# A change to a kernel

A Trainium2 kernel in Tile. Each change is traced through the code before it is run; then its result is given, and at the end why.

## The inputs

From the reference program:

~~~python
D_MODEL = 1024
BATCH = 1
SEQ = 1024
DEPTH = 1
N_HEADS_A = 4
HEAD_DIM_A = 64
W_A = N_HEADS_A * 2 * HEAD_DIM_A
N_HEADS_B = 4
HEAD_DIM_B = D_MODEL // 8
W_B = N_HEADS_B * HEAD_DIM_B
CONV_W = 4
Q_BLOCK = 128
MLSTM_CHUNK = 64
EPS = 1e-6
N_IN = 4 * W_A + 5 * W_B + 2 * N_HEADS_B + 2 * D_MODEL
kernel_name = "hybrid_diffattn_mlstm_gated_merge"
_drawn_inputs = setup_inputs
def setup_inputs(seed: int = 0) -> dict:
    key = jax.random.key(seed)
    ks = jax.random.split(key, 14)
    nrm = jax.random.normal
    x = nrm(ks[0], (BATCH, SEQ, D_MODEL), jnp.float32)
    norm_pre = 1.0 + 0.05 * nrm(ks[1], (DEPTH, D_MODEL), jnp.float32)
    norm_post = 1.0 + 0.05 * nrm(ks[2], (DEPTH, D_MODEL), jnp.float32)
    w_in = nrm(ks[3], (DEPTH, D_MODEL, N_IN), jnp.float32) * D_MODEL ** -0.5
    b_i = 0.1 * nrm(ks[4], (DEPTH, N_HEADS_B), jnp.float32)
    b_f = jnp.linspace(3.0, 6.0, N_HEADS_B, dtype=jnp.float32)[None, :] + 0.01 * nrm(ks[5], (DEPTH, N_HEADS_B), jnp.float32)
    b_if = jnp.concatenate([b_i, b_f], axis=-1)
    conv_qk = nrm(ks[6], (DEPTH, CONV_W, 2 * W_B), jnp.float32) * CONV_W ** -0.5
    lambda_qk = 0.1 * nrm(ks[7], (DEPTH, 4, HEAD_DIM_A), jnp.float32)
    norm_a = 1.0 + 0.05 * nrm(ks[8], (DEPTH, W_A), jnp.float32)
    norm_b = 1.0 + 0.05 * nrm(ks[9], (DEPTH, W_B), jnp.float32)
    w_a = nrm(ks[10], (DEPTH, W_A, D_MODEL), jnp.float32) * W_A ** -0.5
    w_b = nrm(ks[11], (DEPTH, W_B, D_MODEL), jnp.float32) * W_B ** -0.5
    w_out = nrm(ks[12], (DEPTH, D_MODEL, D_MODEL), jnp.float32) * D_MODEL ** -0.5
    return {"x": x, "norm_pre": norm_pre, "norm_post": norm_post, "w_in": w_in,
            "b_if": b_if, "conv_qk": conv_qk, "lambda_qk": lambda_qk,
            "norm_a": norm_a, "norm_b": norm_b, "w_a": w_a, "w_b": w_b, "w_out": w_out}
def setup_inputs(seed=0):
    import zlib
    import numpy as np
    out = dict(_drawn_inputs(seed))
    spreads = {}
    factors = {}
    for name, (base, spread) in spreads.items():
        noise = np.random.default_rng([zlib.crc32(name.encode()), seed]).standard_normal(out[name].shape)
        drawn = base * np.exp(spread * noise) if base else spread * noise
        out[name] = __import__('jax').numpy.asarray(drawn.astype(out[name].dtype))
    for name, factor in factors.items():
        out[name] = (out[name] * factor).astype(out[name].dtype)
    return out
~~~

## The kernel

This version passes the check below. Parts that the changes do not touch are left out, as marked.

~~~python
import math
from contextlib import ExitStack
import concourse.bass as bass
import concourse.tile as tile
from concourse import mybir
from concourse._compat import with_exitstack
from concourse.masks import make_identity
F32 = mybir.dt.float32
F32R = mybir.dt.float32r
AF = mybir.ActivationFunctionType
ALU = mybir.AluOpType
PSUM = bass.MemoryType.PSUM
DRAM = bass.MemoryType.DRAM
P = 128
S = 1024
D = 1024
KT = D // P
NT = S // P
EPS = 1e-6
LAM_INIT = 0.8 - 0.6 * math.exp(-0.3 * 0)
NEG = -1.0e30
QA, KA, VA, ZA = 0, 512, 1024, 1536
QB, KB, VB, OB, ZB = 2048, 2560, 3072, 3584, 4096
GATES, GA, GB = 4608, 4616, 5640
NG = 8
CW = 264
@with_exitstack
def kernel_body(
    ctx: ExitStack,
    tc: tile.TileContext,
    x: bass.AP,
    norm_pre: bass.AP,
    norm_post: bass.AP,
    w_in: bass.AP,
    b_if: bass.AP,
    conv_qk: bass.AP,
    lambda_qk: bass.AP,
    norm_a: bass.AP,
    norm_b: bass.AP,
    w_a: bass.AP,
    w_b: bass.AP,
    w_out: bass.AP,
    out: bass.AP,
):
# ... lines 45 to 54 stand in the diff
    ps_m = ctx.enter_context(tc.tile_pool(name="ps_m", bufs=3, space=PSUM))
    w_in_v = w_in[0].rearrange("(k p) n -> p k n", p=P)
    w_a_v = w_a[0].rearrange("(k p) n -> p k n", p=P)
    w_b_v = w_b[0].rearrange("(k p) n -> p k n", p=P)
    w_out_v = w_out[0].rearrange("(k p) n -> p k n", p=P)
    def acc(name):
# ... lines 61 to 73 stand in the diff
    def load_cols(name, view, c0, nk=KT):
        return load_split(
            name, [P, nk, P], [(lambda r: r, view[:, :, c0 : c0 + P])]
# ... lines 77 to 89 stand in the diff
        ks = slice(half * 4, half * 4 + 4)
# ... lines 91 to 115 stand in the diff
    bif = cp.tile([P, NG], F32, name="bif")
    nc.sync.dma_start(bif, b_if[0].partition_broadcast(P))
    nc.sync.dma_start(
        lqk, lambda_qk[0].rearrange("a b -> (a b)").partition_broadcast(P)
    )
    mhalf = cp.tile([P, 8], F32, name="mhalf")
    nc.gpsimd.memset(mhalf, -0.5)
    ones = cp.tile([P, P], F32, name="ones")
    nc.gpsimd.memset(ones, 1.0)
    tri = cp.tile([P, P], F32, name="tri")
    nc.gpsimd.affine_select(
        out=tri, in_=ones, pattern=[[1, P]], compare_op=ALU.is_ge, fill=0.0,
        base=0, channel_multiplier=-1,
    )
    mask = cp.tile([P, P], F32, name="mask")
    nc.gpsimd.memset(mask, 0.0)
    nc.gpsimd.affine_select(
        out=mask, in_=mask, pattern=[[1, P]], compare_op=ALU.is_ge, fill=NEG,
        base=0, channel_multiplier=-1,
# ... lines 135 to 148 stand in the diff
                nc.tensor.transpose(
                    out=pt[:, j * P : (j + 1) * P],
# ... lines 151 to 202 stand in the diff
    nc.vector.tensor_scalar(cols[:, 0:32], pc[:, 0:32], 0.5, None, ALU.mult)
    nc.vector.tensor_scalar(cols[:, 32:36], pc[:, 32:36], 0.5 * (1.0 - LAM_INIT), None, ALU.mult)
    nc.vector.tensor_scalar(cols[:, 36:40], pc[:, 36:40], 0.5, None, ALU.mult)
    lam_s = cp.tile([P, 4], F32, name="lam_s")
    neglam = cp.tile([P, 1], F32, name="neglam")
    for i in range(2):
        nc.vector.tensor_tensor_reduce(
            out=lj, in0=lqk[:, i * 128 : i * 128 + 64], in1=lqk[:, i * 128 + 64 : i * 128 + 128],
            scale=1.0, scalar=0.0, op0=ALU.mult, op1=ALU.add, accum_out=lam_s[:, i : i + 1],
        )
    nc.scalar.activation(lam_s[:, 2:4], lam_s[:, 0:2], AF.Exp)
    nc.vector.tensor_sub(neglam, lam_s[:, 3:4], lam_s[:, 2:3])
    nc.vector.tensor_scalar(neglam, neglam, -LAM_INIT, None, ALU.add)
    ig = gt[:, 0:4, :].rearrange("p h c -> p (h c)")
    fg = gt[:, 4:8, :].rearrange("p h c -> p (h c)")
    def g32(name, n=32):
        return cp.tile([P, n], F32, name=name)
    ga_abs, ga_y, ga_w, ga_c, lf = (g32(f"gs{i}") for i in range(5))
    nc.vector.scalar_tensor_tensor(out=ga_abs, in0=fg, scalar=-1.0, in1=fg, op0=ALU.mult, op1=ALU.max)
    nc.scalar.activation(ga_y, ga_abs, AF.Exp, scale=-1.0)
    nc.vector.tensor_scalar(ga_w, ga_y, 1.0, None, ALU.add)
    nc.scalar.activation(lf, ga_w, AF.Ln)
    nc.vector.tensor_scalar(ga_c, ga_w, -1.0, None, ALU.add)
    nc.vector.tensor_sub(ga_c, ga_y, ga_c)
    nc.vector.tensor_add(lf, lf, ga_c)
    nc.vector.scalar_tensor_tensor(out=lf, in0=fg, scalar=0.0, in1=lf, op0=ALU.min, op1=ALU.subtract)
    pb = misc("gcum")
    nc.tensor.matmul(pb[:, 0:32], tri, lf, start=True, stop=True)
    nc.tensor.matmul(pb[:, 32:64], ones, lf, start=True, stop=True)
    bb = g32("bb", 64)
    nc.vector.tensor_copy(bb, pb[:, 0:64])
    b_c, bL = bb[:, 0:32], bb[:, 32:64]
    u_c = g32("u_c")
    nc.vector.tensor_sub(u_c, ig, b_c)
    pu = misc("uT")
    nc.tensor.transpose(out=pu[0:32, 0:P], in_=u_c, identity=ident)
    nc.vector.tensor_copy(uT, pu[0:32, 0:P])
    nc.vector.tensor_tensor_scan(
        out=muT[:, 0:P], data0=uT, data1=uT, initial=-3.0e38, op0=ALU.max, op1=ALU.max
    )
    nc.vector.tensor_copy(muT[:, P : 2 * P], muT[:, P - 1 : P].to_broadcast([32, P]))
    pm = misc("mu")
    nc.tensor.transpose(out=pm[:, 0:32], in_=muT[:, 0:P], identity=ident[0:32, 0:32])
    nc.tensor.matmul(pm[:, 32:64], muT[:, P : 2 * P], ident[0:32, 0:32], start=True, stop=True)
    mend, mprev, bLmu = g32("mend"), g32("mprev"), g32("bLmu")
    nc.vector.tensor_add(bLmu, bL, pm[:, 32:64])
    for h in range(4):
        hs = slice(h * 8, h * 8 + 8)
        nc.vector.tensor_tensor_scan(
            out=mend[:, hs], data0=bL[:, hs], data1=bLmu[:, hs], initial=0.0,
            op0=ALU.add, op1=ALU.max,
# ... lines 254 to 258 left out
    gw = g32("gw", 64)
    gexp = g32("gexp", 96)
    g_c, wi_c = gw[:, 0:32], gw[:, 32:64]
    em_c, wk_c, dec_c = gexp[:, 0:32], gexp[:, 32:64], gexp[:, 64:96]
    nc.vector.tensor_tensor(g_c, mprev, pm[:, 0:32], ALU.max)
    nc.vector.tensor_sub(wi_c, mprev, g_c)
    nc.scalar.activation(wi_c, wi_c, AF.Exp)
    nc.vector.scalar_tensor_tensor(out=em_c, in0=b_c, scalar=-1.0, in1=g_c, op0=ALU.mult, op1=ALU.subtract)
    nc.vector.tensor_sub(dec_c, bL, mend)
    nc.vector.tensor_add(wk_c, u_c, dec_c)
    nc.vector.tensor_add(dec_c, dec_c, mprev)
    nc.scalar.activation(gexp, gexp, AF.Exp)
    nc.vector.tensor_scalar(wk_c, wk_c, P ** -0.5, None, ALU.mult)
    pg = misc("gwT")
    nc.tensor.transpose(out=pg[0:64, 0:P], in_=gw, identity=ident)
# ... lines 274 to 337 stand in the diff
        for i, pad in enumerate(pads):
            blk = h + 4 * i
            cv = tp.tile([P, S], F32, tag="CD"[i], name=f"cv{i}_{h}")
            nc.vector.tensor_scalar(cv, pad[:, 0:S], cols[:, blk : blk + 1], None, ALU.mult)
            for t in range(1, 4):
                nc.vector.scalar_tensor_tensor(
                    out=cv, in0=pad[:, t : t + S], scalar=cols[:, t * 8 + blk : t * 8 + blk + 1],
                    in1=cv, op0=ALU.mult, op1=ALU.add,
                )
            th = tp.tile([P, S], F32, tag="E", name=f"th{i}_{h}")
            nc.scalar.activation(th, cv, AF.Tanh)
            nc.vector.scalar_tensor_tensor(
                out=cv, in0=th, scalar=1.0, in1=cv, op0=ALU.add, op1=ALU.mult
            )
            qk.append(cv)
        qc, kc = qk
        dt_ = tp.tile([P, NT, P], F32, tag="F", name=f"dt_{h}")
# ... lines 355 to 358 left out
        qi = tp.tile([P, S], F32, tag="G", name=f"qi_{h}")
# ... lines 360 to 362 left out
        nc.vector.tensor_sub(dt_, mask.unsqueeze(1).to_broadcast([P, NT, P]), dt_)
        nc.gpsimd.tensor_mul(qi, qi, qc)
        raw = tp.tile([P, NT, P + 1], F32, tag="H", name=f"raw_{h}")
        stb = sp.tile([P, 4, NT], F32, tag="stb", name=f"stb_{h}")
        cn = None
        v_h, so_h = vb[h // 2], so[h // 2]
        for c in range(NT):
            hc = h * 8 + c
            cs = slice(c * P, (c + 1) * P)
            nc.scalar.activation(dt_[:, c], dt_[:, c], AF.Exp, bias=u_c[:, hc : hc + 1])
            pst = misc("sT")
            nc.tensor.matmul(pst[:, 0:P], kc[:, cs], qc[:, cs], start=True, stop=True)
            sm = sp.tile([P, P], F32, tag="sm", name="sm")
            nc.vector.scalar_tensor_tensor(
                out=sm, in0=pst[:, 0:P], scalar=P ** -0.5, in1=dt_[:, c], op0=ALU.mult, op1=ALU.mult
            )
            pn = misc("num")
# ... lines 380 to 382 left out
            nc.vector.scalar_tensor_tensor(
                out=raw[:, c], in0=so_h[:, c, h % 2, :], scalar=1.0, in1=pn[:, 0 : P + 1],
                op0=ALU.add, op1=ALU.mult,
            )
            junk = sp.tile([P, P], F32, tag="junk", name="junk")
            nc.scalar.activation(junk, raw[:, c, 0:P], AF.Square, accum_out=stb[:, 1, c : c + 1])
            if c < NT - 1:
                pk = misc("kT")
                nc.tensor.transpose(out=pk[:, 0:P], in_=kc[:, cs], identity=ident)
                kw = sp.tile([P, P], F32, tag="kw", name="kw")
                nc.scalar.activation(kw, pk[:, 0:P], AF.Copy, scale=wk_c[:, hc : hc + 1])
                pu_ = misc("upd")
                nc.tensor.matmul(pu_[:, 0 : P + 1], kw, v_h[:, c, h % 2, :], start=True, stop=True)
                cn_new = sp.tile([P, P + 1], F32, tag="cn", name="cn")
                if c == 0:
                    nc.vector.tensor_copy(cn_new, pu_[:, 0 : P + 1])
                else:
                    nc.vector.scalar_tensor_tensor(
                        out=cn_new, in0=cn, scalar=dec_c[:, hc : hc + 1], in1=pu_[:, 0 : P + 1],
                        op0=ALU.mult, op1=ALU.add,
                    )
                cn = cn_new
        hs = slice(h * 8, h * 8 + 8)
        den = raw[:, :, P]
        ss, dd, rr = (stb[:, i, :] for i in range(1, 4))
        nc.vector.scalar_tensor_tensor(
            out=dd, in0=den, scalar=-1.0, in1=em_c[:, hs], op0=ALU.mult, op1=ALU.max
        )
        nc.vector.tensor_tensor(dd, dd, den, ALU.max)
        nc.vector.scalar_tensor_tensor(
            out=dd, in0=dd, scalar=4.0 * EPS, in1=dd, op0=ALU.mult, op1=ALU.mult
        )
        nc.vector.scalar_tensor_tensor(
            out=ss, in0=ss, scalar=1.0 / P, in1=dd, op0=ALU.mult, op1=ALU.add
        )
        nc.gpsimd.tensor_tensor(rr, ss, mhalf, ALU.pow)
        yt = tp.tile([P, S], F32, tag="N", name=f"yb_{h}")
        return finish_head(raw[:, :, 0:P], rr, cols[:, 36 + h : 37 + h], yt)
    def finish_head(raw, rr, ncol, yt):
        for hf in range(2):
            cs = slice(hf * 4, hf * 4 + 4)
            nc.vector.tensor_mul(
                raw[:, cs], raw[:, cs], rr[:, cs].unsqueeze(2).to_broadcast([P, 4, P])
            )
        return raw, rr, ncol, yt
    def build_gm():
        gm = tp.tile([P, S], F32, tag="L", name="gm")
        nc.gpsimd.iota(gm, pattern=[[-1, S]], base=S - P, channel_multiplier=1,
                       allow_small_or_imprecise_dtypes=True)
        nc.gpsimd.tensor_scalar(gm, gm, -2.0, 0.0, ALU.mult, ALU.add)
        nc.gpsimd.affine_select(
            out=gm, in_=gm, pattern=[[-1, S]], compare_op=ALU.is_ge, fill=-1.0e32,
            base=S - P, channel_multiplier=1,
# ... lines 436 to 461 stand in the diff
            nk = (i + 1) * P
            st = sp.tile([P, 4], F32, tag="ast", name="ast")
            prob = []
            ls = [sth[:, c, i : i + 1] for c in range(2)]
            for c in range(2):
                pss = ps_s.tile([P, S], F32, tag="S", name="S")
                for n0 in range(0, nk, 512):
                    n1 = min(nk, n0 + 512)
# ... lines 470 to 476 stand in the diff
                    scale=-0.125, scalar=3.0e38, op0=ALU.add, op1=ALU.min, accum_out=nm,
                )
                nc.scalar.activation(pr[:, :nk], pr[:, :nk], AF.Exp, bias=nm, scale=-1.0, accum_out=ls[c])
                prob.append(pr)
            nc.vector.reciprocal(st[:, 2:3], ls[1])
            nc.vector.scalar_tensor_tensor(
                out=st[:, 3:4], in0=ls[0], scalar=st[:, 2:3], in1=neglam, op0=ALU.mult, op1=ALU.mult
            )
            nc.vector.scalar_tensor_tensor(
                out=prob[0][:, :nk], in0=prob[1][:, :nk], scalar=st[:, 3:4], in1=prob[0][:, :nk],
                op0=ALU.mult, op1=ALU.add,
            )
            pT = tp.tile([P, NT, P], F32, tag="K", name="pT")
            for j0 in range(0, i + 1, 4):
                j1 = min(i + 1, j0 + 4)
                pt = misc("pT")
                for j in range(j0, j1):
                    nc.tensor.transpose(
                        out=pt[:, (j - j0) * P : (j - j0 + 1) * P],
                        in_=prob[0][:, j * P : (j + 1) * P], identity=ident,
                    )
                nc.scalar.copy(
                    pT[:, j0:j1], pt[:, 0 : (j1 - j0) * P].rearrange("p (j t) -> p j t", t=P)
                )
            pv = misc("pv")
            for j in range(i + 1):
                nc.tensor.matmul(
                    pv[:, 0:P], pT[:, j], va[h // 2][:, j, h % 2, :], start=(j == 0), stop=(j == i)
                )
            nc.scalar.activation(raw[:, i], pv[:, 0:P], AF.Square, accum_out=sth[:, 2, i : i + 1])
            nc.scalar.copy(raw[:, i], pv[:, 0:P])
        l0, ss, dd, rr = sth[:, 0, :], sth[:, 2, :], sth[:, 3, :], sth[:, 4, :]
        nc.vector.scalar_tensor_tensor(out=dd, in0=l0, scalar=EPS, in1=l0, op0=ALU.mult, op1=ALU.mult)
        nc.vector.scalar_tensor_tensor(
            out=ss, in0=ss, scalar=1.0 / P, in1=dd, op0=ALU.mult, op1=ALU.add
# ... lines 512 to 570 stand in the diff
                    f"{name}w{d}", [P, 4, 256],
# ... lines 572 to 579 stand in the diff
                ps = acc("mrg")
                for kt in range(4):
                    y_hi, y_lo = ys[kt]
                    for j, (a, b) in enumerate(((wh, y_hi), (wh, y_lo), (wl, y_hi))):
                        nc.tensor.matmul(
                            ps, a[:, kt, dc], b[:, hs],
                            start=(kt == 0 and j == 0), stop=(kt == 3 and j == 2),
                        )
                nc.vector.scalar_tensor_tensor(
                    out=tg[:, hs], in0=tg[:, hs], scalar=1.0, in1=ps, op0=ALU.add, op1=ALU.mult
# ... lines 590 to 610 stand in the diff
    ssq = cp.tile([P, NT, 4], F32, name="ssq")
    for cc in range(4):
        c0 = cc * 256
        halves = [
            load_split(
                f"o{cc}_{k}", [P, 4, 256],
                [(lambda r: r, w_out_v[:, k * 4 : k * 4 + 4, c0 : c0 + 256])],
            )
            for k in range(2)
        ]
        for tt in range(NT):
            ts_ = slice(tt * P, (tt + 1) * P)
# ... lines 623 to 631 stand in the diff
            nc.scalar.activation(
                junk[:, 0:256], ps[:, 0:256], AF.Square, scale=D ** -0.5,
                accum_out=ssq[:, tt, cc : cc + 1],
            )
            orr = orow[tt // 2][:, tt % 2, :]
            nc.vector.tensor_mul(orr[:, c0 : c0 + 256], ps[:, 0:256], npost[:, c0 : c0 + 256])
            if cc == 0:
                nc.gpsimd.tensor_scalar(
                    ssq[:, tt, 0:1], ssq[:, tt, 0:1], 1.0, 4.0 * EPS, ALU.mult, ALU.add
                )
            else:
                nc.gpsimd.tensor_add(ssq[:, tt, 0:1], ssq[:, tt, 0:1], ssq[:, tt, cc : cc + 1])
# ... lines 644 to 650 stand in the diff
                    nc.vector.scalar_tensor_tensor(
                        out=orr[:, ns], in0=orr[:, ns], scalar=st[:, 2:3], in1=xr[:, ns],
                        op0=ALU.mult, op1=ALU.add,
                    )
                    nc.sync.dma_start(out[0, ts_, ns], orr[:, ns])
_INS = ["x", "norm_pre", "norm_post", "w_in", "b_if", "conv_qk", "lambda_qk",
        "norm_a", "norm_b", "w_a", "w_b", "w_out"]
_OUTS = [((1, S, D), "float32")]
def kernel(**inputs):
    import numpy as _np
    import concourse.bacc as _bacc
    import concourse.tile as _tile
    from concourse import mybir as _mybir
    from concourse.bass_utils import run_bass_kernel_spmd as _run
    nc = _bacc.Bacc("TRN2", target_bir_lowering=False, num_devices=1)
    arrays, args = {}, []
    for name in _INS:
        a = _np.ascontiguousarray(inputs[name])
        arrays[f"in_{name}_dram"] = a
        args.append(nc.dram_tensor(f"in_{name}_dram", a.shape, _mybir.dt.from_np(a.dtype), kind="ExternalInput").ap())
    for i, (shape, dtype) in enumerate(_OUTS):
        dt = _mybir.dt.from_np(_np.dtype(dtype))
        args.append(nc.dram_tensor(f"out_{i}_dram", shape, dt, kind="ExternalOutput").ap())
# ... lines 674 to 677 left out
~~~

## The check

Each version is built for the chip and then run in the instruction-level simulator with its race detector on. The run must end, and the outputs must be finite and agree with the reference within bounds. A version can fail by a data race, a semaphore race, a deadlock, NaN or inf, wrong values, a read of memory that it has not written, or a refusal by the build. The simulator fills memory that was never written with NaN and refuses most reads of bytes that still belong to an earlier tile. Tile gives a tile its slot at its first write; tiles of one tag take their slots in the order in which the code first writes them, while other ready work may be reordered; a deadlock over slots is found when the kernel is built.

## Change 1, to the kernel above

~~~diff
--- before.py
+++ after.py
@@ -45,10 +45,7 @@
     nc = tc.nc
     cp = ctx.enter_context(tc.tile_pool(name="cp", bufs=1))
     hp = ctx.enter_context(tc.tile_pool(name="hp", bufs=1))
-    wp = ctx.enter_context(tc.tile_pool(name="wp", bufs=3))
-    pp = ctx.enter_context(tc.tile_pool(name="pp", bufs=4))
-    tp = ctx.enter_context(tc.tile_pool(name="tp", bufs=1))
-    sp = ctx.enter_context(tc.tile_pool(name="sp", bufs=2))
+    wp = ctx.enter_context(tc.tile_pool(name="wp", bufs=6))
     dp = ctx.enter_context(tc.tile_pool(name="dp", bufs=1, space=DRAM))
     ps_acc = ctx.enter_context(tc.tile_pool(name="ps_acc", bufs=3, space=PSUM))
     ps_s = ctx.enter_context(tc.tile_pool(name="ps_s", bufs=1, space=PSUM))
@@ -61,13 +58,15 @@
         return ps_acc.tile([P, 512], F32, tag="acc", name=name)
     def misc(name):
         return ps_m.tile([P, 512], F32, tag="m", name=name)
-    def load_split(name, shape, parts, pool=None, tags=("wh", "wl"), bufs=3):
-        pool = wp if pool is None else pool
-        raw = wp.tile(shape, F32, tag="raw", name=f"raw_{name}", bufs=2)
+    def load_raw(name, shape, parts):
+        raw = wp.tile(shape, F32, tag="raw", name=f"raw_{name}", bufs=3)
         for dst, src in parts:
             nc.sync.dma_start(dst(raw), src)
-        hi = pool.tile(shape, F32R, tag=tags[0], name=f"wh_{name}", bufs=bufs)
-        lo = pool.tile(shape, F32R, tag=tags[1], name=f"wl_{name}", bufs=bufs)
+        return raw
+    def load_split(name, shape, parts):
+        raw = load_raw(name, shape, parts)
+        hi = wp.tile(shape, F32R, tag="w", name=f"wh_{name}")
+        lo = wp.tile(shape, F32R, tag="w", name=f"wl_{name}")
         nc.scalar.copy(hi, raw)
         nc.vector.tensor_sub(lo, raw, hi.bitcast(F32))
         return hi, lo
@@ -77,13 +76,26 @@
         )
     ident = cp.tile([P, P], F32, name="ident")
     make_identity(nc, ident)
-    hh = hp.tile([P, KT, S], F32R, tag="hh", name="hh")
-    hl = hp.tile([P, KT, S], F32R, tag="hl", name="hl")
-    x_tags = ("I", "I", "J", "H")
+    hblk = [
+        tuple(hp.tile([P, 4, 512], F32R, tag=f"h{n}{p}", name=f"h{n}{p}") for p in "hl")
+        for n in range(4)
+    ]
+    def hview(kt, part, tsl):
+        half, off = divmod(tsl.start, 512)
+        return hblk[half * 2 + kt // 4][part][:, kt % 4, off : off + tsl.stop - tsl.start]
+    pa_ctx = ExitStack()
+    pa = pa_ctx.enter_context(tc.tile_pool(name="pa", bufs=1))
+    sblk = [
+        tuple(pa.tile([P, 4, 512], F32R, tag=f"s{n}{p}", name=f"s{n}{p}") for p in "hl")
+        for n in range(4)
+    ]
+    def half_tile(name):
+        return pa.tile([P, 4, P], F32, tag="u", name=name, bufs=5)
+    def t_tile(name):
+        return pa.tile([P, 4, P], F32, tag="t", name=name, bufs=4)
     x_tiles = []
     def load_x(tt):
-        xt = tp.tile([P, D], F32, tag=x_tags[tt % 4], name=f"x_{tt}",
-                     bufs=2 if x_tags[tt % 4] == "I" else 1)
+        xt = pa.tile([P, D], F32, tag="x", name=f"x_{tt}", bufs=4)
         nc.sync.dma_start(xt, x[0, tt * P : (tt + 1) * P, :])
         x_tiles.append(xt)
     def half_parts(chunk, half):
@@ -91,25 +103,26 @@
         if chunk == 0:
             return CW, [
                 (lambda r: r[:, :, 0:NG], w_in_v[:, ks, GATES : GATES + NG]),
-                (lambda r: r[:, :, NG:CW], w_in_v[:, ks, VB : VB + 256]),
+                (lambda r: r[:, :, NG:CW], w_in_v[:, ks, VA : VA + 256]),
             ]
-        c0 = {1: VB + 256, 2: OB, 3: OB + 256, 4: VA, 5: VA + 256}[chunk]
+        c0 = {1: VA + 256, 2: VB, 3: VB + 256, 4: OB, 5: OB + 256}[chunk]
         return 256, [(lambda r: r, w_in_v[:, ks, c0 : c0 + 256])]
-    def load_chunk(chunk, **kw):
+    def load_chunk(chunk):
         res = []
         for half in range(2):
             n, parts = half_parts(chunk, half)
-            res.append(load_split(f"c{chunk}_{half}", [P, 4, n], parts, **kw))
+            res.append(load_split(f"c{chunk}_{half}", [P, 4, n], parts))
         return n, res
     load_x(0)
-    npre = tp.tile([P, D], F32, tag="N", name="npre")
+    npre = pa.tile([P, D], F32, tag="npre", name="npre")
     nc.sync.dma_start(npre, norm_pre[0].partition_broadcast(P))
     chunk0 = load_chunk(0)
     load_x(1)
-    chunk1 = load_chunk(1, pool=tp, tags=("A", "B"), bufs=2)
-    scr = tp.tile([P, S], F32, tag="L", name="scr")
+    chunk1 = load_chunk(1)
+    scr = pa.tile([P, 512], F32, tag="u", name="scr", bufs=5)
+    scr2 = pa.tile([P, 512], F32, tag="u", name="scr2", bufs=5)
     lqk, lj, rows = scr[:, 0:256], scr[:, 256:320], scr[0:40, 320:448]
-    uT, muT, gwT = scr[0:32, 448:576], scr[0:32, 576:832], scr[0:64, 832:960]
+    uT, muT, gwT = scr2[0:32, 0:128], scr2[0:32, 128:384], scr2[0:64, 384:512]
     nc.sync.dma_start(rows[0:32, :], conv_qk[0].rearrange("t (b p) -> (t b) p", p=P))
     nc.sync.dma_start(rows[32:36, :], norm_a[0].rearrange("(b p) -> b p", p=P))
     nc.sync.dma_start(rows[36:40, :], norm_b[0].rearrange("(b p) -> b p", p=P))
@@ -135,14 +148,17 @@
     )
     def norm_tile(tt):
         xt = x_tiles[tt]
-        junk = tp.tile([P, D], F32, tag="K", name=f"xj_{tt}")
-        st = sp.tile([P, 3], F32, tag="xst", name=f"xst_{tt}")
+        junk = pa.tile([P, D], F32, tag="x", name=f"xj_{tt}", bufs=4)
+        st = cp.tile([P, 3], F32, tag="xst", name=f"xst_{tt}", bufs=2)
         nc.scalar.activation(junk, xt, AF.Square, accum_out=st[:, 0:1])
         nc.vector.tensor_scalar(st[:, 1:2], st[:, 0:1], 1.0 / D, EPS, ALU.mult, ALU.add)
         nc.gpsimd.tensor_tensor(st[:, 2:3], st[:, 1:2], mhalf[:, 0:1], ALU.pow)
         nc.vector.scalar_tensor_tensor(
             out=xt, in0=xt, scalar=st[:, 2:3], in1=npre, op0=ALU.mult, op1=ALU.mult
         )
+        row, off = divmod(tt, 4)
+        dst = (slice(None), slice(None), slice(off * P, (off + 1) * P))
+        pts = []
         for half in range(2):
             pt = misc(f"xT_{tt}_{half}")
             for j in range(4):
@@ -151,52 +167,60 @@
                     in_=xt[:, (half * 4 + j) * P : (half * 4 + j + 1) * P],
                     identity=ident,
                 )
-            dst = (slice(None), slice(half * 4, half * 4 + 4), slice(tt * P, (tt + 1) * P))
+            hi, lo = hblk[row * 2 + half]
             src = pt.rearrange("p (k t) -> p k t", k=4)
-            nc.scalar.copy(hh[dst], src)
-            nc.vector.tensor_sub(hl[dst], src, hh[dst].bitcast(F32))
+            nc.scalar.copy(hi[dst], src)
+            nc.vector.tensor_sub(lo[dst], src, hi[dst].bitcast(F32))
+            pts.append(src)
+            if row == 1 and half == 0:
+                a21 = half_tile("a21")
+                nc.scalar.copy(a21, src)
+        if row == 0:
+            return
+        (a11h, a11l), (a12h, a12l) = ([t[dst].bitcast(F32) for t in hblk[n]] for n in (0, 1))
+        s1, s2, s3, s4 = (t_tile(f"s{n}r") for n in (1, 2, 3, 4))
+        nc.vector.tensor_add(s1, a21, pts[1])
+        nc.gpsimd.tensor_sub(s3, a11h, a21)
+        nc.gpsimd.tensor_add(s3, s3, a11l)
+        nc.gpsimd.tensor_sub(s2, s1, a11h)
+        nc.gpsimd.tensor_sub(s2, s2, a11l)
+        nc.gpsimd.tensor_sub(s4, a12h, s2)
+        nc.gpsimd.tensor_add(s4, s4, a12l)
+        for n, raw in ((0, s1), (2, s3), (1, s2), (3, s4)):
+            hi, lo = sblk[n]
+            nc.scalar.copy(hi[dst], raw)
+            nc.vector.tensor_sub(lo[dst], raw, hi[dst].bitcast(F32))
     def tok_mm(chunk, tt):
         n, halves = chunk
         ps = acc("tok")
         ts_ = slice(tt * P, (tt + 1) * P)
         for kt in range(KT):
             wh, wl = halves[kt // 4]
-            for i, (a, b) in enumerate(((hh, wh), (hh, wl), (hl, wh))):
+            for i, (a, b) in enumerate(((0, wh), (0, wl), (1, wh))):
                 nc.tensor.matmul(
-                    ps[:, :n], a[:, kt, ts_], b[:, kt % 4, :],
+                    ps[:, :n], hview(kt, a, ts_), b[:, kt % 4, :],
                     start=(kt == 0 and i == 0), stop=(kt == KT - 1 and i == 2),
                 )
         return ps
     gt = cp.tile([P, NG, NT], F32, name="gt")
-    def big(name, shape, dtype=F32):
-        return pp.tile(shape, dtype, tag="p", name=name)
-    vb = [big(f"vb_{i}", [P, NT, 2, P + 1]) for i in range(2)]
-    so = [big(f"so_{i}", [P, NT, 2, P + 1]) for i in range(2)]
-    for i in range(2):
-        nc.gpsimd.memset(vb[i][:, :, :, P : P + 1], 1.0)
-        nc.gpsimd.memset(so[i][:, :, :, P : P + 1], 0.0)
-    def tok_pass(ch, chunk, tt):
-        ps = tok_mm(chunk, tt)
-        src = ps[:, 0:256].rearrange("p (h e) -> p h e", h=2)
-        if ch == 0:
-            nc.vector.tensor_add(gt[:, :, tt], ps[:, 0:NG], bif)
-            nc.vector.tensor_copy(
-                vb[0][:, tt, :, 0:P], ps[:, NG:CW].rearrange("p (h e) -> p h e", h=2)
-            )
-        elif ch == 1:
-            nc.scalar.copy(vb[1][:, tt, :, 0:P], src)
-        elif ch < 4:
-            nc.scalar.activation(so[ch - 2][:, tt, :, 0:P], src, AF.Tanh, scale=0.5)
-        else:
-            nc.scalar.copy(va[ch - 4][:, tt], src)
+    va_d = dp.tile([NT, P, 512], F32, name="va_d")
+    y_d = dp.tile([8, P, S], F32, name="y_d")
+    z_d = dp.tile([8, P, S], F32, name="z_d")
+    g_d = dp.tile([16, P, S], F32, name="g_d")
+    qk_d = dp.tile([4, 2, 2, P, S], F32, name="qk_d")
     norm_tile(0)
     for tt in range(NT):
         if tt + 2 < NT:
             load_x(tt + 2)
         if tt + 1 < NT:
             norm_tile(tt + 1)
-        tok_pass(0, chunk0, tt)
-        tok_pass(1, chunk1, tt)
+        vst = pa.tile([P, 512], F32, tag="u", name="vst", bufs=5)
+        ps = tok_mm(chunk0, tt)
+        nc.vector.tensor_add(gt[:, :, tt], ps[:, 0:NG], bif)
+        nc.vector.tensor_copy(vst[:, 0:256], ps[:, NG:CW])
+        ps = tok_mm(chunk1, tt)
+        nc.scalar.copy(vst[:, 256:512], ps[:, 0:256])
+        nc.sync.dma_start(va_d[tt], vst)
     cols = cp.tile([P, 40], F32, name="cols")
     pc = misc("rowsT")
     nc.tensor.transpose(out=pc[:, 0:40], in_=rows, identity=ident[0:40, 0:40])
@@ -274,64 +298,153 @@
     nc.vector.tensor_copy(gwT, pg[0:64, 0:P])
     gw_d = dp.tile([64, P], F32, name="gw_d")
     nc.sync.dma_start(gw_d, gwT)
-    def proj_half(wt, half, rh=None, rl=None, ks=None):
-        wh, wl = wt
-        rh = hh if rh is None else rh
-        rl = hl if rl is None else rl
-        ks = [(k, k) for k in range(KT)] if ks is None else ks
+    def strassen(name, cols2, emit):
+        raws = [
+            load_raw(
+                f"{name}_{half}", [P, 4, 256],
+                [
+                    (lambda r, j=j: r[:, :, j * P : (j + 1) * P],
+                     w_in_v[:, half * 4 : half * 4 + 4, c : c + P])
+                    for j, c in enumerate(cols2)
+                ] if cols2[1] != cols2[0] + P else
+                [(lambda r: r, w_in_v[:, half * 4 : half * 4 + 4, cols2[0] : cols2[0] + 256])],
+            )
+            for half in range(2)
+        ]
+        b11, b12 = raws[0][:, :, 0:P], raws[0][:, :, P:256]
+        b21, b22 = raws[1][:, :, 0:P], raws[1][:, :, P:256]
+        t1, t2, t3, t4 = (t_tile(f"t{n}") for n in (1, 2, 3, 4))
+        nc.gpsimd.tensor_sub(t1, b12, b11)
+        nc.gpsimd.tensor_sub(t2, b22, t1)
+        nc.gpsimd.tensor_sub(t3, b22, b12)
+        nc.gpsimd.tensor_sub(t4, b21, t2)
+        def product(ps, rhs, raw, start, stop):
+            wt = wp.tile([P, 2, 4, P], F32R, tag="w", name=f"wt_{name}")
+            nc.scalar.copy(wt[:, 0], raw)
+            nc.vector.tensor_sub(wt[:, 1], raw, wt[:, 0].bitcast(F32))
+            for kt in range(4):
+                for j, (a, b) in enumerate(((0, 0), (0, 1), (1, 0))):
+                    nc.tensor.matmul(
+                        ps, wt[:, a, kt], rhs[b][:, kt],
+                        start=(start and kt == 0 and j == 0), stop=(stop and kt == 3 and j == 2),
+                    )
+        def utile(nm):
+            return pa.tile([P, 512], F32, tag="u", name=nm, bufs=5)
+        outs = [pa.tile([P, S], F32, tag="x", name=f"o{j}_{name}", bufs=4) for j in range(2)]
+        def oview(i, j):
+            return outs[j][:, i * 512 : i * 512 + 512]
+        a11, a12, _, a22 = hblk
+        s1, s2, s3, s4 = sblk
+        pa_, pb_ = acc("sa"), misc("sb")
+        x1, u2, u3 = utile("x1"), utile("u2"), utile("u3")
+        product(pa_, a11, b11, True, False)
+        nc.scalar.copy(x1, pa_)
+        product(pb_, s2, t2, True, True)
+        nc.vector.tensor_add(u2, x1, pb_)
+        product(pa_, a12, b21, False, True)
+        emit(0, 0, pa_, oview(0, 0))
+        pc_, pd_ = acc("sc"), misc("sd")
+        product(pc_, s3, t3, True, False)
+        nc.vector.tensor_add(u3, u2, pc_)
+        product(pd_, s1, t1, True, False)
+        nc.vector.tensor_add(oview(1, 1), u3, pd_)
+        emit(1, 1, None, oview(1, 1))
+        product(pc_, a22, t4, False, True)
+        nc.vector.tensor_add(oview(1, 0), u2, pc_)
+        emit(1, 0, None, oview(1, 0))
+        product(pd_, s4, b22, False, True)
+        nc.vector.tensor_add(oview(0, 1), u2, pd_)
+        emit(0, 1, None, oview(0, 1))
+        return outs
+    def emit_gate(i, j, ps, dst):
+        nc.scalar.activation(dst, dst if ps is None else ps, AF.Tanh, scale=0.5)
+    def emit_z(i, j, ps, dst):
+        th = pa.tile([P, 512], F32, tag="npre", name="zth")
+        if ps is not None:
+            nc.scalar.copy(dst, ps)
+        nc.scalar.activation(th, dst, AF.Tanh, scale=0.5)
+        nc.vector.scalar_tensor_tensor(
+            out=dst, in0=th, scalar=1.0, in1=dst, op0=ALU.add, op1=ALU.mult
+        )
+    def emit_raw(i, j, ps, dst):
+        if ps is not None:
+            nc.scalar.copy(dst, ps)
+    def strassen_qk(h):
+        outs = strassen(f"qk{h}", (QA + h * P, KA + h * P), emit_raw)
+        for j in range(2):
+            hi = pa.tile([P, S], F32R, tag="x", name=f"qkh{j}", bufs=4)
+            nc.scalar.copy(hi, outs[j])
+            nc.sync.dma_start(qk_d[h, j, 0], hi.bitcast(F32))
+            nc.vector.tensor_sub(outs[j], outs[j], hi.bitcast(F32))
+            nc.sync.dma_start(qk_d[h, j, 1], outs[j])
+    def strassen_to(name, c0, emit, dst, slot):
+        outs = strassen(name, (c0, c0 + P), emit)
+        for j in range(2):
+            nc.sync.dma_start(dst[slot + j], outs[j])
+    for i in range(2):
+        strassen_to(f"zb{i}", ZB + i * 256, emit_z, z_d, 4 + 2 * i)
+    for h in range(4):
+        strassen_qk(h)
+    for i in range(4):
+        strassen_to(f"gb{i}", GB + i * 256, emit_gate, g_d, 8 + 2 * i)
+    for i in range(2):
+        strassen_to(f"za{i}", ZA + i * 256, emit_z, z_d, 2 * i)
+    for i in range(4):
+        strassen_to(f"ga{i}", GA + i * 256, emit_gate, g_d, 2 * i)
+    pa_ctx.close()
+    pp = ctx.enter_context(tc.tile_pool(name="pp", bufs=4))
+    tp = ctx.enter_context(tc.tile_pool(name="tp", bufs=1))
+    sp = ctx.enter_context(tc.tile_pool(name="sp", bufs=2))
+    def big(name, shape, dtype=F32):
+        return pp.tile(shape, dtype, tag="p", name=name)
+    vb = [big(f"vb_{i}", [P, NT, 2, P + 1]) for i in range(2)]
+    so = [big(f"so_{i}", [P, NT, 2, P + 1]) for i in range(2)]
+    for i in range(2):
+        nc.gpsimd.memset(vb[i][:, :, :, P : P + 1], 1.0)
+        nc.gpsimd.memset(so[i][:, :, :, P : P + 1], 0.0)
+    def run_tok(ch):
+        chunk = load_chunk(ch)
+        for tt in range(NT):
+            ps = tok_mm(chunk, tt)
+            src = ps[:, 0:256].rearrange("p (h e) -> p h e", h=2)
+            if ch < 4:
+                nc.scalar.copy(vb[ch - 2][:, tt, :, 0:P], src)
+            else:
+                nc.scalar.activation(so[ch - 4][:, tt, :, 0:P], src, AF.Tanh, scale=0.5)
+    def proj_half(wt, half):
         ps = acc("proj")
-        ts_ = slice(half * 512, half * 512 + 512)
-        n = len(ks)
-        for i, (kw, kr) in enumerate(ks):
-            for j, (a, b) in enumerate(((wh, rh), (wh, rl), (wl, rh))):
+        tsl = slice(half * 512, half * 512 + 512)
+        for kt in range(KT):
+            for j, (a, b) in enumerate(((0, 0), (0, 1), (1, 0))):
                 nc.tensor.matmul(
-                    ps, a[:, kw, :], b[:, kr, ts_],
-                    start=(i == 0 and j == 0), stop=(i == n - 1 and j == 2),
+                    ps, wt[a][:, kt, :], hview(kt, b, tsl),
+                    start=(kt == 0 and j == 0), stop=(kt == KT - 1 and j == 2),
                 )
         return ps
-    y_d = dp.tile([8, P, S], F32, name="y_d")
-    def proj_raw(name, col, tag, pad):
+    def proj_pad(name, col, tag):
         wt = load_cols(name, w_in_v, col)
         dst = tp.tile([P, S + 4], F32, tag=tag, name=f"r_{name}", bufs=2)
-        if pad:
-            nc.gpsimd.memset(dst[:, 0:3], 0.0)
-        o = 3 if pad else 0
+        nc.gpsimd.memset(dst[:, 0:3], 0.0)
         for half in range(2):
             ps = proj_half(wt, half)
-            nc.scalar.copy(dst[:, o + half * 512 : o + half * 512 + 512], ps)
+            nc.scalar.copy(dst[:, 3 + half * 512 : 3 + half * 512 + 512], ps)
         return dst
     def qk_proj_b(h):
-        return (proj_raw(f"qb{h}", QB + h * P, "A", True),
-                proj_raw(f"kb{h}", KB + h * P, "B", True))
-    def qk_proj_a(h):
-        return (proj_raw(f"qa{h}", QA + h * P, "A", False),
-                proj_raw(f"ka{h}", KA + h * P, "B", False))
-    def gate_z(col, head, slot):
+        return (proj_pad(f"qb{h}", QB + h * P, "A"), proj_pad(f"kb{h}", KB + h * P, "B"))
+    def gate_z(head, slot):
         raw, rr, ncol, yt = head
-        wt = load_cols(f"z{col}", w_in_v, col)
-        ths = []
-        for half in range(2):
-            ps = proj_half(wt, half)
-            th = sp.tile([P, 512], F32, tag="zt", name="zt")
-            nc.scalar.activation(th, ps, AF.Tanh, scale=0.5)
+        for hf in range(2):
+            hs = slice(hf * 512, hf * 512 + 512)
+            zt = sp.tile([P, 512], F32, tag="zt", name="zt")
+            nc.sync.dma_start(zt, z_d[slot, :, hs])
+            pt = misc("yT")
+            for j in range(4):
+                nc.tensor.transpose(
+                    out=pt[:, j * P : (j + 1) * P], in_=raw[:, hf * 4 + j], identity=ident
+                )
             nc.vector.scalar_tensor_tensor(
-                out=th, in0=th, scalar=1.0, in1=ps, op0=ALU.add, op1=ALU.mult
-            )
-            ths.append(th)
-            if half == 1:
-                continue
-            for hf in range(2):
-                pt = misc("yT")
-                for j in range(4):
-                    nc.tensor.transpose(
-                        out=pt[:, j * P : (j + 1) * P], in_=raw[:, hf * 4 + j], identity=ident
-                    )
-                nc.scalar.activation(
-                    yt[:, hf * 512 : hf * 512 + 512], pt, AF.Copy, scale=ncol
-                )
-        for half in range(2):
-            hs = slice(half * 512, half * 512 + 512)
-            nc.gpsimd.tensor_mul(yt[:, hs], yt[:, hs], ths[half])
+                out=yt[:, hs], in0=pt, scalar=ncol, in1=zt, op0=ALU.mult, op1=ALU.mult
+            )
         nc.sync.dma_start(y_d[slot], yt)
     def mlstm_head(h, pads):
         qk = []
@@ -436,26 +549,28 @@
         )
         return gm
     h0, h1 = slice(0, 64), slice(64, 128)
-    def attn_head(h, qk, gm):
+    def load_stacks(h):
+        if h % 2 == 0:
+            qs = [tp.tile([P, S], F32R, tag="A", name=f"qs{c}_{h}", bufs=2) for c in range(2)]
+            khh = [tp.tile([P, S], F32R, tag="B", name=f"khh{c}_{h}", bufs=2) for c in range(2)]
+            kll = [tp.tile([P, S], F32R, tag="CD"[c], name=f"kll{c}_{h}") for c in range(2)]
+        else:
+            qs = [tp.tile([P, S], F32R, tag="EF"[c], name=f"qs{c}_{h}") for c in range(2)]
+            k2 = hp.tile([P, 2, S], F32R, tag="h0h", name=f"khh_{h}")
+            khh = [k2[:, c] for c in range(2)]
+            k2 = hp.tile([P, 2, S], F32R, tag="h0l", name=f"kll_{h}")
+            kll = [k2[:, c] for c in range(2)]
+        for c in range(2):
+            cr = slice(c * 64, c * 64 + 64)
+            for part, hr in ((0, h0), (1, h1)):
+                nc.sync.dma_start(qs[c][hr, :].bitcast(F32), qk_d[h, 0, part, cr, :])
+                nc.sync.dma_start(khh[c][hr, :].bitcast(F32), qk_d[h, 1, 0, cr, :])
+                nc.sync.dma_start(kll[c][hr, :].bitcast(F32), qk_d[h, 1, 1, cr, :])
+        return qs, khh, kll
+    def attn_head(h, stacks, gm):
         if h > 0:
             nc.gpsimd.tensor_scalar(gm, gm, 0.25, 0.0, ALU.mult, ALU.add)
-        qs = [tp.tile([P, S], F32R, tag="CD"[c], name=f"qs{c}_{h}") for c in range(2)]
-        khh = [tp.tile([P, S], F32R, tag="EF"[c], name=f"khh{c}_{h}") for c in range(2)]
-        kll = [tp.tile([P, S], F32R, tag="GH"[c], name=f"kll{c}_{h}") for c in range(2)]
-        tmp = tp.tile([P, S], F32R, tag="J", name=f"qtmp_{h}")
-        q, k = (t[:, 0:S] for t in qk)
-        nc.scalar.copy(qs[0][h0, :], q[h0, :])
-        nc.scalar.copy(tmp[h1, :], q[h1, :])
-        nc.vector.tensor_sub(tmp[h0, :], q[h0, :], qs[0][h0, :].bitcast(F32))
-        nc.vector.tensor_sub(qs[1][h1, :], q[h1, :], tmp[h1, :].bitcast(F32))
-        nc.sync.dma_start(qs[0][h1, :].bitcast(F32), tmp[h0, :].bitcast(F32))
-        nc.sync.dma_start(qs[1][h0, :].bitcast(F32), tmp[h1, :].bitcast(F32))
-        for c, hr in ((0, h0), (1, h1)):
-            nc.scalar.copy(khh[c][hr, :], k[hr, :])
-            nc.vector.tensor_sub(kll[c][hr, :], k[hr, :], khh[c][hr, :].bitcast(F32))
-        for kk in (khh, kll):
-            nc.sync.dma_start(kk[0][h1, :].bitcast(F32), kk[0][h0, :].bitcast(F32))
-            nc.sync.dma_start(kk[1][h0, :].bitcast(F32), kk[1][h1, :].bitcast(F32))
+        qs, khh, kll = stacks
         raw = tp.tile([P, NT, P], F32, tag="N", name=f"oa_{h}")
         sth = sp.tile([P, 5, NT], F32, tag="sth", name=f"sth_{h}")
         for i in range(NT):
@@ -470,7 +585,7 @@
                     lhs = qs[c][:, i * P : (i + 1) * P]
                     nc.tensor.matmul(pss[:, n0:n1], lhs, khh[c][:, n0:n1], start=True, stop=False)
                     nc.tensor.matmul(pss[:, n0:n1], lhs, kll[c][:, n0:n1], start=False, stop=True)
-                pr = tp.tile([P, S], F32, tag="IJ"[c], name=f"p{c}", bufs=2 - c)
+                pr = tp.tile([P, S], F32, tag="GHJJ"[2 * c + i % 2], name=f"p{c}")
                 nm = st[:, c : c + 1]
                 nc.vector.tensor_tensor_reduce(
                     out=pr[:, :nk], in0=pss[:, :nk], in1=gm[:, (7 - i) * P : S],
@@ -512,59 +627,56 @@
         )
         nc.gpsimd.tensor_tensor(rr, ss, mhalf, ALU.pow)
         return finish_head(raw, rr, cols[:, 32 + h : 33 + h], raw.rearrange("p c t -> p (c t)"))
-    def run_tok(ch):
-        chunk = load_chunk(ch)
-        if ch >= 4:
-            va.append(big(f"va_{ch}", [P, NT, 2, P]))
-        for tt in range(NT):
-            tok_pass(ch, chunk, tt)
-    va = []
     nxt = qk_proj_b(0)
     run_tok(2)
+    run_tok(4)
+    gm = build_gm()
     for h in range(4):
-        yt = mlstm_head(h, nxt)
-        nxt = qk_proj_b(h + 1) if h < 3 else qk_proj_a(0)
-        gate_z(ZB + h * P, yt, 4 + h)
+        head = mlstm_head(h, nxt)
+        if h < 3:
+            nxt = qk_proj_b(h + 1)
+        gate_z(head, 4 + h)
         if h == 0:
             run_tok(3)
-        if h == 2:
-            run_tok(4)
-    gm = build_gm()
+            run_tok(5)
+    va = []
+    for i in range(2):
+        va_i = hp.tile([P, NT, 2, P], F32, tag=f"h1{'hl'[i]}", name=f"va_{i}")
+        nc.sync.dma_start(
+            va_i.rearrange("p t h e -> p t (h e)"),
+            va_d[:, :, i * 256 : i * 256 + 256].rearrange("t p e -> p t e"),
+        )
+        va.append(va_i)
+    stacks = load_stacks(0)
     for h in range(4):
-        yt = attn_head(h, nxt, gm)
-        if h < 3:
-            nxt = qk_proj_a(h + 1)
-        gate_z(ZA + h * P, yt, h)
-        if h == 0:
-            run_tok(5)
+        nxt = load_stacks(h + 1) if h < 3 else None
+        head = attn_head(h, stacks, gm)
+        gate_z(head, h)
+        stacks = nxt
     mr = [big(f"m_{i}", [P, 2, S]) for i in range(4)]
-    def split_y(name, slot, tags):
+    def split_y(name, slot, tiles):
         res = []
         for h in range(4):
-            src = wp.tile([P, S], F32, tag="raw", name=f"{name}_{h}", bufs=2)
-            nc.sync.dma_start(src, y_d[slot + h])
-            y_hi = tp.tile([P, S], F32R, tag=tags[h], name=f"{name}h_{h}", bufs=tbufs[tags[h]])
-            y_lo = tp.tile([P, S], F32R, tag=tags[4 + h], name=f"{name}l_{h}", bufs=tbufs[tags[4 + h]])
+            src = load_raw(f"{name}_{h}", [P, S], [(lambda r: r, y_d[slot + h])])
+            y_hi, y_lo = tiles(h)
             nc.scalar.copy(y_hi, src)
             nc.vector.tensor_sub(y_lo, src, y_hi.bitcast(F32))
             res.append((y_hi, y_lo))
         return res
-    tbufs = {t: (2 if t in "ABI" else 1) for t in "ABCDEFGHIJKLMN"}
-    def merge_pass(name, gcol, w_v, slot, tags, first, ahead):
-        gates = {}
+    yb_t = [hp.tile([P, 2, S], F32R, tag=t, name=f"yb_{t}") for t in ("h2h", "h2l", "h3h", "h3l")]
+    def yb_tiles(h):
+        return yb_t[h][:, 0], yb_t[h][:, 1]
+    def ya_tiles(h):
+        if h < 2:
+            return tuple(
+                tp.tile([P, S], F32R, tag="AB"[h], name=f"ya{h}{p}", bufs=2) for p in "hl"
+            )
+        return tuple(
+            tp.tile([P, S], F32R, tag=("CD", "EF")[h - 2][p], name=f"ya{h}{p}") for p in range(2)
+        )
+    def merge_pass(name, gslot, w_v, slot, tiles, first):
         wts = {}
-        def gate(d):
-            wt = load_cols(f"{name}g{d}", w_in_v, gcol + d * P)
-            if first:
-                tg = mr[d // 2][:, d % 2, :]
-            else:
-                tg = tp.tile([P, S], F32, tag="CD"[d % 2], name=f"{name}t")
-            for half in range(2):
-                ps = proj_half(wt, half)
-                nc.scalar.activation(
-                    tg[:, half * 512 : half * 512 + 512], ps, AF.Tanh, scale=0.5
-                )
-            gates[d] = tg
+        ys = split_y(f"y{name}", slot, tiles)
         def merge(d):
             if d % 2 == 0:
                 wts[d // 2] = load_split(
@@ -572,8 +684,9 @@
                     [(lambda r: r, w_v[:, :, d * P : d * P + 256])],
                 )
             wh, wl = wts[d // 2]
-            tg = gates.pop(d)
             md = mr[d // 2][:, d % 2, :]
+            tg = md if first else tp.tile([P, S], F32, tag="GH"[d % 2], name=f"{name}t")
+            nc.sync.dma_start(tg, g_d[gslot + d])
             dc = slice((d % 2) * P, (d % 2) * P + P)
             for half in range(2):
                 hs = slice(half * 512, half * 512 + 512)
@@ -590,21 +703,19 @@
                 )
                 if not first:
                     nc.vector.tensor_add(md[:, hs], md[:, hs], tg[:, hs])
-        for d in range(ahead):
-            gate(d)
-        ys = split_y(f"y{name}", slot, tags)
         for d in range(8):
-            if d + ahead < 8:
-                gate(d + ahead)
             merge(d)
-    merge_pass("b", GB, w_b_v, 4, "CDEFGHNK", True, 4)
-    merge_pass("a", GA, w_a_v, 0, "AABBIIJL", False, 1)
-    mh = hp.tile([P, KT, S], F32R, tag="hh", name="mh")
-    ml = hp.tile([P, KT, S], F32R, tag="hl", name="ml")
-    for d in range(8):
-        src = mr[d // 2][:, d % 2, :]
-        nc.scalar.copy(mh[:, d], src)
-        nc.vector.tensor_sub(ml[:, d], src, mh[:, d].bitcast(F32))
+    merge_pass("b", 8, w_b_v, 4, yb_tiles, True)
+    merge_pass("a", 0, w_a_v, 0, ya_tiles, False)
+    m_hl = []
+    for i in range(4):
+        m_hi = hp.tile([P, 2, S], F32R, tag=f"h{i}h", name=f"mh_{i}")
+        m_lo = hp.tile([P, 2, S], F32R, tag=f"h{i}l", name=f"ml_{i}")
+        for j in range(2):
+            src = mr[i][:, j, :]
+            nc.scalar.copy(m_hi[:, j], src)
+            nc.vector.tensor_sub(m_lo[:, j], src, m_hi[:, j].bitcast(F32))
+        m_hl.append((m_hi, m_lo))
     npost = tp.tile([P, D], F32, tag="K", name="npost")
     nc.sync.dma_start(npost, norm_post[0].partition_broadcast(P))
     orow = [big(f"o_{i}", [P, 2, D]) for i in range(4)]
@@ -623,9 +734,9 @@
             ps = acc("out")
             for kt in range(KT):
                 wh, wl = halves[kt // 4]
-                for i, (a, b) in enumerate(((mh, wh), (mh, wl), (ml, wh))):
+                for i, (a, b) in enumerate(((0, wh), (0, wl), (1, wh))):
                     nc.tensor.matmul(
-                        ps[:, 0:256], a[:, kt, ts_], b[:, kt % 4, :],
+                        ps[:, 0:256], m_hl[kt // 2][a][:, kt % 2, ts_], b[:, kt % 4, :],
                         start=(kt == 0 and i == 0), stop=(kt == KT - 1 and i == 2),
                     )
             junk = sp.tile([P, 512], F32, tag="zt", name="oj")
@@ -644,7 +755,7 @@
             if cc == 3:
                 st = sp.tile([P, 3], F32, tag="ost", name="ost")
                 nc.gpsimd.tensor_tensor(st[:, 2:3], ssq[:, tt, 0:1], mhalf[:, 0:1], ALU.pow)
-                xr = tp.tile([P, D], F32, tag="EF"[tt % 2], name="xr")
+                xr = tp.tile([P, D], F32, tag="JL"[tt % 2], name="xr")
                 nc.sync.dma_start(xr, x[0, ts_, :])
                 for n0 in range(0, D, 512):
                     ns = slice(n0, n0 + 512)
~~~

### Trace

1. The hunks in order.
 - Pools: `wp` has bufs=6; `pp`, `tp` and `sp` are opened later.
 - `load_split` takes hi and lo from one tag "w"; `load_raw` uses "raw" with 3 bufs.
 - `hh`/`hl` become `hblk` (tags h0h..h3l); a pool `pa` holds `sblk` and tags u(5), t(4), x(4), npre.
 - Chunks are renumbered; chunk 1 now also loads into `wp`; `scr` is split into two "u" tiles.
 - `norm_tile` builds the Strassen sums s1..s4.
 - The token loop stages `vst` and stores it to `va_d`.
 - `strassen` and its emitters write `z_d`, `g_d` and `qk_d`; then `pa` closes.
 - Padded projections, `gate_z` from DRAM, `load_stacks`, tags GHJJ for `pr`.
 - `va` reloads into h1h/h1l; the merges load gates; `m_hl` replaces `mh`/`ml`; `xr` moves to J/L.

2. Space while `pa` is open, in bytes per partition.
 - `hp`: 8 × 8192 = 65536.
 - `pa`: 65536 + u 10240 + t 8192 + x 16384 + npre 4096 = 104448.
 - `wp`: the largest "w" or "raw" tile is 4·264·4 = 4224, so (6+3) × 4224 = 38016.
 - These make 208000. The Trainium skill gives about 208 KiB usable, leaving about 4,800.
 - `cp` as printed, small tiles rounded to 32: ident, ones, tri, mask 2048; bif, mhalf 64; xst 64; gt 256; cols 160; lam_s, neglam 64; gs 640; bb 256; u_c 128; mend, mprev, bLmu 384; gw 256; gexp 384; ssq 128, together 4832.
 - The printed total is 212832, which fits in about 208 KiB with next to nothing to spare. Lines 254 to 258 are left out, so this is no proof; nothing printed exceeds the limit.

3. PSUM: `ps_acc` 3 banks, `ps_s` [P, 1024] fp32 in 2, `ps_m` 3. That is 8 of 8, as before.

4. How many "w" slots does the start need?
 - `load_chunk(0)` calls `load_split` for two halves, and each makes `hi = wp.tile(shape, F32R, tag="w", ...)` and `lo = wp.tile(... tag="w" ...)`: four tiles.
 - `chunk1 = load_chunk(1)` makes four more. The old line passed `pool=tp, tags=("A", "B"), bufs=2`, which gave chunk 1 its own slots; that is gone.
 - No bufs argument is given, so the pool's 6 apply. First writes follow code order: c0_0 hi/lo, c0_1 hi/lo, c1_0 hi/lo fill slots 1 to 6. c1_1 hi is the seventh and must wait for a release.

5. Can one of the six be released before c1_1 is needed?
 - c0_0 and c0_1 are read by `tok_mm(chunk0, tt)` for every tt from 0 to 7; their last reader is at tt = 7.
 - c1_0 is read by `tok_mm(chunk1, tt)` at kt 0 to 3, again up to tt = 7.
 - So the earliest release needs either all eight chunk-0 passes or all eight chunk-1 passes. `wh, wl = halves[kt // 4]` makes each chunk-1 pass need c1_1 from kt = 4.

6. Could all eight chunk-0 passes run ahead of the chunk-1 passes, as ready work may be reordered?
 - Each pass takes an "acc" tile, 3 slots, first written in code order: c0 t0, c1 t0, c0 t1, c1 t1, c0 t2, c1 t2, c0 t3.
 - c0 t0 completes and is evacuated into `gt` and `vst`. c1 t0 may write kt = 0..3 from c1_0, then stops with its accumulator held. c0 t1 completes.
 - c1 t1 takes a freed bank and stops likewise; c0 t2 takes the last one and completes; c1 t2 takes it and stops.
 - All three accumulators are now held by half-finished chunk-1 sums. c0 t3 has no bank, so c0 t7 is never reached and no c0 tile is released.

7. The staging tiles give the same bound on their own. `vst` uses tag "u" with 5 slots; `scr` holds one until the gate work after the loop. Each `vst` also needs `nc.scalar.copy(vst[:, 256:512], ps[:, 0:256])` from the chunk-1 sum before its DMA and release. So four at most can be live, and from tt = 3 `a21` competes for them; vst of t7 is out of reach.

8. The cycle: c1_1 hi waits for a "w" release; that waits for the tt = 7 matmuls; those wait for an accumulator; that waits for c1 t0, which waits for c1_1. No reordering opens it, and the raw tag is no way out: with 3 slots the fourth raw load needs only raw c0_0, which frees after its split.

9. The remaining places.
 - "x": x0, x1, xj0, x2, xj1 rotate, each junk released after its Square; closes.
 - `strassen` `product` uses one "w" tile at a time; closes.
 - Reopened groups: `product(pa_, a12, b21, False, True)` adds to bits set by the first product in its own bank, with `start` only once; the `nc.scalar.copy(x1, pa_)` between is the synchronised partial read that the skill permits.
 - Later `run_tok` holds four "w" and `load_cols` two, which is six; `w_out` halves need four per cc.
 - `nc.gpsimd` operations in `norm_tile` read SBUF copies (`a21`, `s1`), while the PSUM operand `pts[1]` goes to VectorE; legal.
 - `load_stacks` for odd h reuses h0h/h0l after the token passes; its slot wait is ordinary.

10. Weighing: the space total is tight but fits on the printed lines. The slot cycle is met in the first token passes on every schedule, and it is found while the kernel is built. The forecast is a deadlock over tag "w".

Verdict before the run: it deadlocks (chance of passing: 4 in 100).

### Result

The version deadlocked.

~~~text
DeadlockException: Deadlock detected!
Tile wh_c1_1_127 (needed by I-129, InstTensorCopy from kernel.py::70) is waiting for a slot of tag 'w' of pool 'wp' (bufs=6); all of that tag's slots are held by wh_c0_0_106, wh_c0_1_113, wh_c1_0_121, wl_c0_0_107, wl_c0_1_114, wl_c1_0_122.
Tile raw_zb1_0_1066 (needed by I-1067, InstDMACopy from kernel.py::64) is waiting for a slot of tag 'raw' of pool 'wp' (bufs=3); all of that tag's slots are held by raw_c1_1_125, raw_zb0_0_919, raw_zb0_1_921.
Tile tok_451 (needed by I-452, InstMatmult from kernel.py::200) is waiting for a slot of tag 'acc' of pool 'ps_acc' (bufs=3); all of that tag's slots are held by tok_226, tok_303, tok_380.
Tile xT_6_1_620 (needed by I-621, InstMatmult from kernel.py::165) is waiting for a slot of tag 'm' of pool 'ps_m' (bufs=3); all of that tag's slots are held by xT_5_0_513, xT_5_1_522, xT_6_0_611.
If the tiles on a line above must be live at the same time, raise bufs= for their tag or give some of them another tag.
  line 785, in kernel: with _tile.TileContext(nc) as tc:
~~~

## Trying a fix

Steps 4 to 8 found it: `wh_c1_1_127` is the seventh "w" tile against bufs=6, and tok_226, tok_303 and tok_380 hold "acc". Step 2's space forbids two more slots. The repair must let every chunk-0 pass finish, freeing four slots, without any chunk-1 accumulator open.

~~~diff
--- before.py
+++ after.py
@@ -219,7 +219,10 @@
         nc.vector.tensor_add(gt[:, :, tt], ps[:, 0:NG], bif)
         nc.vector.tensor_copy(vst[:, 0:256], ps[:, NG:CW])
+        nc.sync.dma_start(va_d[tt, :, 0:256], vst[:, 0:256])
+    for tt in range(NT):
+        vst = pa.tile([P, 512], F32, tag="u", name="vst1", bufs=5)
         ps = tok_mm(chunk1, tt)
         nc.scalar.copy(vst[:, 256:512], ps[:, 0:256])
-        nc.sync.dma_start(va_d[tt], vst)
+        nc.sync.dma_start(va_d[tt, :, 256:512], vst[:, 256:512])
     cols = cp.tile([P, 40], F32, name="cols")
     pc = misc("rowsT")
~~~

All chunk-0 passes now take "acc" and "u" before any chunk-1 pass, so they finish with four "w" tiles and release them to `c1_1`. The two stores cover disjoint columns of `va_d`, and no tag grows. The remaining risks are the printed space total, with next to nothing spare beside left-out lines, and a fault in the Strassen or attention phases that the deadlock hid. The order argument is firm, so a pass is more likely than not. Chance of passing: 77 in 100.

The patched version stopped with an error in the simulator.

~~~text
RuntimeError: Attempt to read from psum tensor sa_949 but that data is in the middle of an accumulation group. 
~~~

### A second try, on top of the first

The first fault is gone: the build now ends without a deadlock, and a second fault that it hid shows in the simulator. `sa_949` is the tile of `acc("sa")`. The added line `product(pa_, a11, b11, True, False)` opens its group with stop false. Next `nc.scalar.copy(x1, pa_)` reads the bank, while only `product(pa_, a12, b21, False, True)` would close the group. The check refuses that read, though step 9 let it pass. `pc_` is read the same way into `u3`, and `pd_` into `oview(1, 1)`. This repair closes every group before its read. Each of the seven products becomes its own closed group, and VectorE adds the pairs: `x1` and `u3` already hold the first sums, and `oview(0, 1)` can keep `u2` plus the first `pd_`. This depends on no sum surviving a closed group.

~~~diff
--- before.py
+++ after.py
@@ -341,21 +341,23 @@
         pa_, pb_ = acc("sa"), misc("sb")
         x1, u2, u3 = utile("x1"), utile("u2"), utile("u3")
-        product(pa_, a11, b11, True, False)
+        product(pa_, a11, b11, True, True)
         nc.scalar.copy(x1, pa_)
         product(pb_, s2, t2, True, True)
         nc.vector.tensor_add(u2, x1, pb_)
-        product(pa_, a12, b21, False, True)
-        emit(0, 0, pa_, oview(0, 0))
+        product(pa_, a12, b21, True, True)
+        nc.vector.tensor_add(oview(0, 0), x1, pa_)
+        emit(0, 0, None, oview(0, 0))
         pc_, pd_ = acc("sc"), misc("sd")
-        product(pc_, s3, t3, True, False)
+        product(pc_, s3, t3, True, True)
         nc.vector.tensor_add(u3, u2, pc_)
-        product(pd_, s1, t1, True, False)
+        product(pd_, s1, t1, True, True)
         nc.vector.tensor_add(oview(1, 1), u3, pd_)
+        nc.vector.tensor_add(oview(0, 1), u2, pd_)
         emit(1, 1, None, oview(1, 1))
-        product(pc_, a22, t4, False, True)
-        nc.vector.tensor_add(oview(1, 0), u2, pc_)
+        product(pc_, a22, t4, True, True)
+        nc.vector.tensor_add(oview(1, 0), u3, pc_)
         emit(1, 0, None, oview(1, 0))
-        product(pd_, s4, b22, False, True)
-        nc.vector.tensor_add(oview(0, 1), u2, pd_)
+        product(pd_, s4, b22, True, True)
+        nc.vector.tensor_add(oview(0, 1), oview(0, 1), pd_)
         emit(0, 1, None, oview(0, 1))
         return outs
~~~

Every read of `pa_`, `pc_` and `pd_` now follows a closed group, and Tile holds each overwriting product until the earlier reads are done. The four blocks still sum the same products: `u3` already contains `u2` plus the first `pc_`, and `oview(0, 1)` gathers both `pd_` products. No tile is added; `x1` and `u3` merely live longer within five "u" slots. The build already succeeded, so space fits. What remains is a value fault or a race in the later phases, which no run has reached. Chance of passing: 84 in 100.

The patched version passed the check.

The run confirms that separate passes open the slot cycle and that closing all seven products satisfies the check; it was not run on a chip. Together the patches cure both faults for the check. They give up interleaved chunk passes and accumulating product pairs in PSUM, with two more `tensor_add` calls per `strassen`. Two sentences of the first try, "Step 2's space forbids two more slots" and "The repair must let every chunk-0 pass finish", are too strong. By the printed lines, one buffer fewer in each of "raw" and "x" frees 4224 + 4096 = 8320 bytes of the 8448 for two "w" slots, so with a little more freed, more slots were another place to mend. This count rests in part on left-out lines.

## Why change 1 failed

The deciding rule comes from the code and the first message: tiles of one tag that must be live together need as many slots. Here eight must be live through the token loop, against the `bufs=6` of `wp`. In the passing kernel chunk 1 used `pool=tp, tags=("A", "B"), bufs=2`, slots of its own.

The second fault has another rule, which comes from the second message: for matmuls issued as here, the simulator refuses a read of PSUM data that is in the middle of an accumulation group. The change opened three groups with stop false, in `pa_`, `pc_` and `pd_`, and read each before its second product. The earlier `proj_half` and the token passes closed each group before reading it. The Trainium skill's PSUM page allows a synchronised read of a partial sum on hardware and says that `last_mm` has no observable effect there, so this objection belongs to the check.

On a chip. The build stops while the instructions are being ordered, so no program exists and nothing reaches a chip.

The trace in hindsight. The forecast of a deadlock was right. Steps 4 to 6 decided it: eight tiles against six slots, no release before tt = 7, and three accumulators caught by half-finished chunk-1 sums. `raw_c1_1_125` holding a raw slot agrees with step 8. Recounted, step 2 gives 208000 + 4832 = 212832, with next to nothing spare; it rested in part on left-out lines, as it says, and the later builds ended. Step 9 passed the groups continued after a read on the ground of what hardware permits. The first version never reached them, and the run of the first try showed that the check refuses such a read. The patched version closes every group before it is read, so it does not test the continued form.

To carry over. When a change moves tiles from separate tags into one shared tag, count the tiles that must be live at once, here two chunks × two halves × hi and lo, against bufs, and find the last reader that would free the first slot. When it reads a PSUM sum that a later matmul continues, ask what the check allows as well as what the hardware allows.
